# A change to a kernel

A Trainium2 kernel in raw Bass. Each change is traced through the code before it is run; then its result is given, and at the end why.

## The inputs

From the reference program:

~~~python
D_MODEL = 1024
BATCH = 1
SEQ = 1024
DEPTH = 2
CTX_LEN = 256
GRID_W = 64
MIX_W = D_MODEL
FOURIER_W = MIX_W // 4
FOURIER_GROUPS = 4
FOURIER_GD = FOURIER_W // FOURIER_GROUPS
POOL_W = MIX_W // 4
POOL_WINDOWS = (2, 4, 8, 16)
POOL_GD = POOL_W // len(POOL_WINDOWS)
ATTN_W = MIX_W - FOURIER_W - POOL_W
QK_DIM = 64
V_DIM = 2 * QK_DIM
N_HEADS = ATTN_W // V_DIM
QK_W = N_HEADS * 2 * QK_DIM
Q_BLOCK = 128
ROPE_THETA = 10000.0
EPS = 1e-6
A_OFF = 0
B_OFF = A_OFF + FOURIER_W
Q_OFF = B_OFF + POOL_W
K_OFF = Q_OFF + QK_W
V_OFF = K_OFF + QK_W
G_OFF = V_OFF + ATTN_W
IN_W = G_OFF + MIX_W
DEPTH_2 = 1
CHUNK = 64
SUB = 16
N_SUB = CHUNK // SUB
A_HEADS = 8
A_DK = 128
A_KEY = A_HEADS * A_DK
A_DV = D_MODEL // A_HEADS
B_HEADS = 4
B_KEY = D_MODEL // 2
B_DK = B_KEY // B_HEADS
B_DV = D_MODEL // B_HEADS
B_RANK = 16
B_GATE_NORM = 16.0
C_HEADS = 8
C_DK = 128
C_KEY = C_HEADS * C_DK
C_DV = D_MODEL // C_HEADS
C_CONV = 4
C_QKV = 2 * C_KEY + D_MODEL
D_FF = 4 * D_MODEL
def setup_inputs(seed=0):
    out = dict(first_inputs(seed))
    for name, value in second_inputs(seed + 1).items():
        if name != "x":
            out[name + "_2"] = value
    return out
def setup_inputs(seed=0):
    import zlib
    import numpy as np
    out = dict(_drawn_inputs(seed))
    spreads = {}
    factors = {'qk_norm_g': 8.0, 'lam_vecs': 2.81, 'subln_g': 3.789}
    for name, (base, spread) in spreads.items():
        noise = np.random.default_rng([zlib.crc32(name.encode()), seed]).standard_normal(out[name].shape)
        drawn = base * np.exp(spread * noise) if base else spread * noise
        out[name] = jnp.asarray(drawn.astype(out[name].dtype))
    for name, factor in factors.items():
        out[name] = (out[name] * factor).astype(out[name].dtype)
    return out
~~~

## The kernel

This version passes the check below. Parts that the changes do not touch are left out, as marked.

~~~python
from contextlib import ExitStack, contextmanager
import math
import concourse.bass as bass
import concourse.mybir as mybir
F32 = mybir.dt.float32
F32R = mybir.dt.float32r
ALU = mybir.AluOpType
ACT = mybir.ActivationFunctionType
AX = mybir.AxisListType
P = 128
D = 1024
KD = D // P
SEQ, CTX = 1024, 256
NT, NTC = SEQ // P, CTX // P
# ... lines 15 to 19 left out
HEADS, QK, DV = 4, 64, 128
# ... lines 21 to 41 left out
    before = nc.snapshot_sems()
# ... lines 43 to 45 left out
def modulations(C):
# ... lines 47 to 50 left out
    with ExitStack() as st:
# ... lines 52 to 54 left out
        HALF = P // 2
# ... lines 56 to 142 left out
        def _(pe):
# ... lines 144 to 151 left out
            for m in range(0, N, 2):
# ... lines 153 to 156 left out
                for k in range(KD):
                    for n in (m, m + 1):
                        half = slice(HALF * (n % 2), HALF * (n % 2 + 1))
                        mm = pe.matmul(ps[half, n % NB, :], sc[:, k, :], w[:, n % NB, k, :], start=(k == 0), stop=(k == KD - 1))
# ... lines 161 to 203 left out
def norm_project(C, tag, x_in, norms, segs, gains=(), next_loads=None):
# ... lines 205 to 208 left out
    with ExitStack() as st:
# ... lines 210 to 247 left out
        part = lambda ap, half, t: ap[:, half * KH:(half + 1) * KH, t * P:(t + 1) * P]
# ... lines 249 to 263 left out
        def _(pe):
            def product(s, kh, j, u):
                for k in range(KH):
                    kk = kh * KH + k
                    for q, (first, second) in enumerate(((0, 0), (0, 1), (1, 0))):
# ... lines 269 to 272 left out
                        else:
                            cc, half = j // 2, j % 2
                            lhsT, rhs = w[:, kh, k, cc * P:(cc + 1) * P], h[:, kk, half * CH:(half + 1) * CH]
# ... lines 276 to 457 left out
        def _(sp):
# ... lines 459 to 479 left out
            def step(s, i, b, target, chunk):
# ... lines 481 to 484 left out
                for j in range(s["per"]):
# ... lines 486 to 494 left out
                    else:
                        cc, half = j // 2, j % 2
                        dst = s["out"][ds((s["group"] * i + b) * CH + cc * P, P), half * CH:(half + 1) * CH]
# ... lines 498 to 522 left out
def seven_products(C, x_in, first, groups, gains):
# ... lines 524 to 526 left out
    NOPS, UN = 7, 14
    PAD, JOBS = 16, 3 * C_HEADS
    XS = (0, 4, 1, 3, 6, 5, 2)
    NQ = len(groups)
    NU = UN * NQ
    with ExitStack() as st:
# ... lines 533 to 620 left out
        blk = lambda half, t: ((0, 1), (6, 2))[t // 4][half]
        part = lambda x, half, t: x[blk(half, t)][:, :, (t % 4) * P:(t % 4 + 1) * P]
# ... lines 623 to 1060 left out
        def _(dve):
# ... lines 1062 to 1097 left out
                    return
                i, u = g % UN // 2, g % 2
                dve.wait_ge(s_hi, g + 1)
                dve.tensor_tensor(tl[:, g % 2], (R11, T, R21, R12, R22, R11, R21)[i][:, 2 * u:2 * u + 2], th[:, g % 2], ALU.subtract).then_inc(s_lo, 1)
            def T1(q):
                for b in range(2):
                    dve.wait_ge(s_R[b], 16 * (q + 1))
                dve.tensor_tensor(R12, R12, R11, ALU.subtract).then_inc(s_T1, 1)
            def T2(q):
                dve.wait_ge(s_R[3], 16 * (q + 1))
                dve.drain()
                dve.tensor_tensor(T[:], R22, R12, ALU.subtract).then_inc(s_T2, 1)
            def T3(q):
                dve.drain()
                dve.tensor_tensor(R11, T[:], R11, ALU.subtract).then_inc(s_T3, 1)
            def T4(q):
                dve.drain()
                dve.tensor_tensor(R21, R21, T[:], ALU.subtract).then_inc(s_T4, 1)
            def joined(q, i, j):
                dve.wait_ge(s_pm, 4 * (NOPS * q + i) + j + 1)
                if i == 1:
                    dve.wait_ge(s_U, 4 * q + j + 1)
                product = ps[:, 4 * ((NOPS * q + i) % 2) + j, :]
                if i == 1 or i == 3:
                    to = (U2 if i == 1 else U1)[:, j, :]
                else:
                    n = out_n(q, i, j)
                    dve.wait_ge(s_st[n % SG], 16 * (n // SG))
                    to = stg[:, n % SG, :]
                dve.tensor_tensor(to, (U2 if i in (3, 6) else U1)[:, j, :], product, ALU.add).then_inc(s_C, 1)
                if i == 5:
                    dve.tensor_tensor(U2[:, j, :], U2[:, j, :], product, ALU.add).then_inc(s_C, 1)
            def log_decay(n):
                dve.wait_ge(s_ln, n + 1)
                dve.scalar_tensor_tensor(cv[:], z, 0.0, cv[:], ALU.min, ALU.subtract).then_inc(s_lt, 1)
                if n < A_HEADS:
                    dve.drain()
                    dve.tensor_tensor(z, cv[:], z, ALU.subtract).then_inc(s_kz, 1)
            def other_taps(n):
                dve.wait_ge(s_tap, n + 1)
                for tap in (1, 2, 3):
                    if tap > 1:
                        dve.drain()
                    e = dve.scalar_tensor_tensor(cv[:], taken(tap), weight(n, tap), cv[:], ALU.mult, ALU.add)
                e.then_inc(s_cv, 1)
            for i in range(2):
                scaled(i)
            for i in range(NT):
                shape(i)
                if i == 0:
                    for kh in range(2):
                        split(kh, 0)
                if i + 2 < NT:
                    scaled(i + 2)
            split(0, 1)
            for u in range(1, NB, 2):
                take(0, u)
            split(1, 1)
            unit_lo(0)
            unit_lo(1)
            dve.wait_ge(s_nh, 1)
            dve.tensor_tensor(narrow_lo[:], narrow[:], narrow_hi[:], ALU.subtract).then_inc(s_nl, 1)
            dve.wait_ge(s_T, NT)
            dve.wait_ge(s_lA, NT)
            sub, add = ALU.subtract, ALU.add
            chain(T[:], (xh[0][:], None), (xh[6][:], sub), (xl[0][:], add), (xl[6][:], sub)).then_inc(s_sum, 1)
            sum_lo(1, 5, T[:])
            chain(U1[:], (xh[6][:], None), (xh[2][:], add), (xl[6][:], add), (xl[2][:], add)).then_inc(s_sum, 1)
            chain(U2[:], (U1[:], None), (xh[0][:], sub), (xl[0][:], sub)).then_inc(s_sum, 1)
            sum_lo(2, 4, U2[:])
            T1(0)
            chain(T[:], (xh[1][:], None), (U2[:], sub), (xl[1][:], add)).then_inc(s_sum, 1)
            for u in range(1, NB, 2):
                take(1, u)
            sum_lo(3, 3, U1[:])
            sum_lo(4, 6, T[:])
            T2(0)
            for g in range(NU):
                q, i, u = g // UN, g % UN // 2, g % 2
                if g % UN == 2:
# ... lines 1178 to 1188 stand in the diff
                        joined(q, i, j)
                if g == 4:
                    dve.wait_ge(s_ab, 1)
                    dve.tensor_copy(C.ab[:], ps[:, 4, 0:NT * 2 * RANK].rearrange("p (t n) -> p t n", n=2 * RANK)[:, :, RANK:2 * RANK]).then_inc(s_abt, 1)
                if g in job_at and u == 0:
                    other_taps(job_at[g])
                if g - 1 in job_at and u == 0:
                    other_taps(job_at[g - 1])
                if g - 1 in keys_at:
                    log_decay(keys_at[g - 1])
def prepare_space(C, l):
    nc, ins = C.nc, C.ins
    tiles = NT if l == DEPTH - 1 else NTA
    NR = 3
    F = Shared()
    F.NR = NR
    sizes = lambda s: 4 * math.prod(s[1:])
    own = [("flip", [P, P]), ("G1n", [P, 2, P]), ("ytx", [P, 2, 2, CH + 8]), ("rev", [P, 2, FW]), ("dftc", [P, 2, NTC, CTX]),
           ("band", [P, 5, 4, P]), ("wfb", [P, 2, P]), ("wpb", [P, 2, P]), ("psc", [P, 2, P]), ("G", [P, 2, 2, P]),
           ("ytc", [P, 2, 2, CTX]), ("sq", [P, 2, 2 * 512]), ("ss", [P, 2, 16]), ("rs", [P, 2, 16]), ("nrm", [P, 2, 2 * 512]),
           ("t1", [P, 2 * 512]), ("mixf", [P, tiles, 2 * FW]), ("dft1", [P, NT, CH])]
    early = [("ab", [P, tiles, 2 * FW]), ("dft0", [P, NT, CH]), ("raw", [P, NR, 2 * 512]), ("nyq", [P, 8]), ("chan", [P, 2, P]),
             ("gq", [P, 2, QK]), ("cg", [P, 2, NT, QK]), ("sg", [P, 2, NT, QK])]
    kept = 4 * (2 * HEADS * (SEQ + CTX))
    busy = 4 * (2 * KD * (SEQ + CTX) + 3 * KD * CH + 4 * CH)
    with ExitStack() as st:
        sb = lambda n, s: st.enter_context(nc.sbuf_tensor(f"f{l}_{n}", s, F32))
        sb("kept", [P, kept // 4])
        F.tensors = [sb(n, s) for n, s in own]
        sb("busy", [P, (busy - kept - sum(sizes(s) for n, s in own)) // 4])
        F.tensors += [sb(n, s) for n, s in early]
    ab, dft0, raw, nyq, chan, gq, cg, sg = F.tensors[len(own):]
    sem = lambda n: nc.alloc_semaphore(f"f{l}_{n}")
    F.s_rope = sem("rope_loaded")
    F.s_raw = [sem(f"qk_loaded{b}") for b in range(NR)]
    F.s_ab = sem("ab_loaded")
    F.s_tab = sem("tables_loaded")
    F.s_dft = [sem(f"dft_loaded{b}") for b in range(2)]
    def load_dft(sp, g):
        sp.dma_start((dft0, F.tensors[len(own) - 1])[g][:], ins["t_dft_x"][g].rearrange("(k p) n -> p k n", p=P)[:, :, 0:CH]).then_inc(F.s_dft[g], 16)
    F.load_dft = load_dft
    def rows_ab(sp, t0, t1):
        sp.dma_start(ab[:, t0:t1], C.p_dram[t0 * P:t1 * P, 0:2 * FW].rearrange("(t p) n -> p t n", p=P)).then_inc(F.s_ab, 16)
    def first_columns(sp):
        load_dft(sp, 0)
        rows_ab(sp, 0, NT)
        sp.dma_start(nyq[:, 0:1], ins["t_nyq"]).then_inc(F.s_ab, 16)
        sp.dma_start(gq[:].rearrange("p a b -> p (a b)"),
                     ins["qk_norm_g"][l].rearrange("a b -> (a b)").partition_broadcast(P)).then_inc(F.s_rope, 16)
        for q in range(2):
            for w in range(2):
                sp.dma_start((cg, sg)[q][:, w], ins["t_rope"][q].rearrange("(t p) n -> p t n", p=P)).then_inc(F.s_rope, 16)
        sp.dma_start(chan[:], ins["t_chan"].rearrange("g p n -> p g n")).then_inc(F.s_tab, 16)
    def queries_keys(sp):
        for n in range(NR):
            sp.dma_start(raw[:, n], C.p_dram[n * P:(n + 1) * P, Q0:Q0 + 1024]).then_inc(F.s_raw[n], 16)
    def context_rows(sp):
        if tiles > NT:
            rows_ab(sp, NT, tiles)
    F.next_loads = (first_columns, queries_keys, context_rows)
    return F
def prepare(C, l, F):
    nc, ins = C.nc, C.ins
    last = l == DEPTH - 1
    tiles = NT if last else NTA
    NR = F.NR
    with ExitStack() as st:
        sem = lambda n: nc.alloc_semaphore(f"f{l}_{n}")
        (flip, G1n, ytx, rev, dftc, band, wfb, wpb, psc, G, ytc, sq, ss, rs, nrm, t1, mixf, dft1,
         ab, dft0, raw, nyq, chan, gq, cg, sg) = F.tensors
        dft = (dft0, dft1)
        ps = st.enter_context(nc.psum_tensor(f"f{l}_ps", [P, 8, CH], F32))
        py = lambda d: ps[:, d % 2, :]
        pg = ps[:, 2, :].rearrange("p (g c n) -> p g c n", g=2, c=2)
        pp = lambda t: ps[:, 2 + t % 2, 0:2 * P].rearrange("p (c n) -> p c n", c=2)
        po = lambda t: ps[:, 2 + at[t] % 2, :]
        pn = lambda c: ps[:, 2 + c, 0:1]
        pr = lambda t: ps[:, t % 2, 0:FW]
        pt = lambda n: ps[:, 4 + 2 * (n % 2):6 + 2 * (n % 2), :].rearrange("p b (k n) -> p (b k) n", n=P)
        s_rope, s_raw, s_ab, s_tab, s_dft = F.s_rope, F.s_raw, F.s_ab, F.s_tab, F.s_dft
# ... lines 1269 to 1292 left out
        HALF = NT // 2
# ... lines 1294 to 1584 left out
def attention_out(C, l, x_in, x_out):
# ... lines 1586 to 1590 left out
    with ExitStack() as st:
# ... lines 1592 to 1701 left out
        def _(pe):
# ... lines 1703 to 1760 left out
            def product(t, half, part):
                if part == 0:
                    if 2 * t + half > 0:
                        pe.wait_ge(s_up, 2 * t + half)
                    if half == 0:
# ... lines 1766 to 1768 left out
                cols = slice(half * CH, (half + 1) * CH)
# ... lines 1770 to 1775 left out
            for n in range(HEADS * (tiles + 2)):
# ... lines 1777 to 1784 left out
                to, half, part = out_piece(t, h)
                if 0 <= to < tiles:
                    product(to, half, part)
# ... lines 1788 to 1790 left out
        def _(act):
# ... lines 1792 to 1807 left out
            def take_y(t):
                for r in range(2):
                    act.wait_ge(s_t, ring_y[t] + r + 1)
                    if t >= 2 and r == 0:
                        act.wait_ge(s_po, 2 * (t - 1))
                    act.copy(yTh[:, t % 2, 4 * r:4 * r + 4, :].rearrange("p a b -> p (a b)"), tp(r)).then_inc(s_tc, 1)
# ... lines 1814 to 1820 left out
            for n in range(HEADS * (tiles + 2)):
# ... lines 1822 to 1825 left out
                if h == 2 and 1 <= t <= tiles:
                    take_y(t - 1)
# ... lines 1828 to 1840 left out
        def _(dve):
# ... lines 1842 to 1906 left out
            def update(t, half):
                b, c = t % 2, slice(half * CH, (half + 1) * CH)
                dve.wait_ge(s_po, 2 * t + half + 1)
                if t in (0, NT) and half == 0:
# ... lines 1911 to 1913 left out
                if half == 0:
                    dve.wait_ge(s_x[b], 16 * (t // 2 + 1))
                e = dve.tensor_tensor(xt[:, b, c], xt[:, b, c], up[:], ALU.add)
                if half == 1:
# ... lines 1918 to 1922 left out
            def split_y(t):
                for r in range(2):
                    dve.wait_ge(s_tc, ring_y[t] + r + 1)
                    two = (slice(None), t % 2, slice(4 * r, 4 * r + 4))
                    dve.tensor_tensor(yTl[two], tp(r).rearrange("p (a b) -> p a b", b=P), yTh[two], ALU.subtract).then_inc(s_yl, 1)
            maxima(0)
            for n in range(HEADS * (tiles + 2)):
# ... lines 1930 to 1932 left out
                if h == 2 and 1 <= t <= tiles:
                    split_y(t - 1)
# ... lines 1935 to 1940 left out
                to, half, part = out_piece(t, h)
                if part == 1 and 0 <= to < tiles:
                    update(to, half)
# ... lines 1944 to 2999 left out
def closing(C, out):
# ... lines 3001 to 3003 left out
    NQ = FF // D
    NOPS, UN, ADDS = 7, 14, 28
# ... lines 3006 to 3016 left out
    with ExitStack() as st:
# ... lines 3018 to 3047 left out
        quarter = lambda x, half, kh: x[:, kh * KH:(kh + 1) * KH, half * CH:(half + 1) * CH]
# ... lines 3049 to 3300 left out
                    pe.wait_ge(s_xl, READY[n])
                for u in range(2):
                    units_ready(n, u)
                    for j in range(4):
                        if u == 0:
                            bank_free(n, j)
                        if n == 0 and u == 1 and j == 2:
                            turn_normed(NT - 1)
                        mm = triples(n, u, j, slice(j * P, (j + 1) * P))
                        if u == 1:
                            mm.then_inc(s_pm, 1)
                    if u == 0:
                        mm.then_inc(s_u0, 1)
            n = 2 * NP - 1
            for u in range(2):
                units_ready(n, u)
            for j in range(4):
                bank_free(n, j)
                for u in range(2):
                    mm = triples(n, u, j, slice(j * P, (j + 1) * P))
                mm.then_inc(s_pm, 1)
        @block.scalar
        def _(act):
            def take_y(t):
                if t >= 2:
                    act.wait_ge(s_o, 2 * (t - 1))
                act.wait_ge(s_T, t + 1)
                act.copy(yh[:, t % 2], pt).then_inc(s_Tc, 1)
            def square(t):
                act.wait_ge(s_o, 2 * t + 2)
                if t >= 2:
                    act.wait_ge(s_mo, t - 1)
                act.drain()
                act.activation(junk[:], flat(po(t)), ACT.Square, accum_out=ms2[:, t % 2, 0:1]).then_inc(s_sm, 1)
            def norm_rows(t):
                act.wait_ge(s_xf, t + 1)
                if t > 0:
                    act.wait_ge(s_nT, t)
                act.activation(xs[:], xr[:, t % 2, :], ACT.Square, accum_out=nms[:, t % 2, 0:1]).then_inc(s_nm, 1)
                act.wait_ge(s_nr, t + 1)
                act.activation(xs[:], xr[:, t % 2, :], ACT.Copy, scale=nms[:, t % 2, 1:2]).then_inc(s_nx, 1)
            def norm_take(t):
                act.wait_ge(s_nT, t + 1)
                for k in range(KD):
                    to = A[t // HT][k // KH][:, k % KH, (t % HT) * P:(t % HT + 1) * P]
                    e = act.activation(to, pn[:, k, :], ACT.Copy, scale=C.mlp_scale[:, 0, k:k + 1])
                e.then_inc(s_nc, 1)
            def x_hi(b, src):
                act.copy(xh[b][:], src[:]).then_inc(s_xh, 1)
            def unit_hi(n):
                if n >= ALL:
                    return
                unit_used(act, n - (2 if n < UP + 4 else 4))
                q, i = n // UN, n % UN // 2
                if n < UP:
                    ready, count = ((s_R[0], 16 * (q + 1)), (s_R[2], 16 * (q + 1)), (s_T2, q + 1), (s_T1, q + 1), (s_R[3], 16 * (q + 1)), (s_T3, q + 1), (s_T4, q + 1))[i]
                else:
                    ready, count = ((s_R[0], 16 * (q + 1)), (s_R[2], 16 * (q + 1)), (s_T2, q + 1), (s_T4, q + 1), (s_T3, q + 1), (s_T1, q + 1), (s_R[3], 16 * (q + 1)))[i]
                act.wait_ge(ready, count)
                act.copy(w_hi(n), source(n)).then_inc(s_hi, 1)
                if n >= UP:
                    v = n - UP
                    f = v // UN
                    ready, count = ((s_H[0], 16 * (f + 1)), (s_H[1], 16 * (f + 1)), (s_S2, f + 1), (s_H[3], 16 * (f + 1)), (s_S3, f + 1), (s_S1, f + 1), (s_S4, f + 1))[i]
                    act.wait_ge(ready, count)
                    act.copy(h_hi(v), hidden(v)).then_inc(s_hh, 1)
            def partial(q, j):
                act.wait_ge(s_pm, 4 * NOPS * q + j + 1)
                if q > 0:
                    act.wait_ge(s_C, ADDS * (q - 1) + added[5] + 2 * j + 1)
                else:
                    act.wait_ge(s_sum, 4)
                act.copy(U1[:, j, :], tile(NOPS * q, j)).then_inc(s_U, 1)
            def relu(q, i, j):
                act.wait_ge(s_C, ADDS * q + added[i] + (2 * j if i == 5 else j) + 1)
                act.activation(stg[:, j, :], stg[:, j, :], ACT.Relu).then_inc(s_r, 1)
            def row_sums(t, half, rows):
                act.activation(waste, rows[:, t % HT, :], ACT.Square, accum_out=ms[:, t, half:half + 1]).then_inc(s_sq, 1)
                act.drain()
            act.wait_ge(C.s_w_out, 16)
# ... lines 3381 to 3387 stand in the diff
                if t >= 2:
                    norm_take(t - 2)
                if t == NT - 2:
                    act.drain()
                    x_hi(0, A11)
                if t == NT - 1:
                    act.wait_ge(s_T, NT)
                    unit_hi(0)
# ... lines 3396 to 3403 stand in the diff
            for n in range(ALL):
                q, i, u = n // UN, n % UN // 2, n % 2
                if n < UP:
                    unit_hi(n + 2)
                else:
                    if n == UP:
                        act.wait_ge(s_pm, 4 * NP)
                        act.wait_ge(s_C, base)
                        for x in range(4):
                            act.wait_ge(s_st[x], 16 * 4 * NQ)
                        unit_hi(n + 2)
                        unit_hi(n + 3)
                    unit_hi(n + 4)
                if n == 0:
                    norm_take(NT - 1)
                elif n == 1:
                    act.wait_ge(s_sum, 3)
                    x_hi(4, A11)
                elif n == 2:
                    x_hi(3, S1)
                elif n == 3:
                    x_hi(2, A22)
                elif n == 4:
                    x_hi(5, A21)
                elif n == 5:
                    act.wait_ge(s_xl, 6)
                    x_hi(6, S4)
                if u == 1 and q < NQ:
                    for j in range(4):
                        if i == 0:
                            partial(q, j)
                        elif i in (1, 4, 5, 6):
                            relu(q, i, j)
                if u == 1 and q == NQ:
                    for j in range(4):
                        act.wait_ge(s_pm, 4 * (NP + i) + j + 1)
                        act.copy(acc[i][:, j, :], tile(NP + i, j)).then_inc(s_C, 1)
                if u == 1 and q == 2 * NQ - 1:
                    if i == 2:
                        act.wait_ge(s_u2, 1)
                        for t in range(HT):
                            row_sums(t, 0, c11)
                    elif i == 4:
                        for t in range(HT, NT):
                            act.wait_ge(s_c21, t - HT + 1)
                            row_sums(t, 0, p4)
                    elif i == 5:
                        for t in range(HT, NT):
                            act.wait_ge(s_c22, t - HT + 1)
                            row_sums(t, 1, u6)
                    elif i == 6:
                        for t in range(HT):
                            act.wait_ge(s_C, last + 24 + t + 1)
                            row_sums(t, 1, p3)
        @block.gpsimd
        def _(pool):
            def norm_root(t):
                pool.wait_ge(s_nm, t + 1)
                inverse_root(C, pool, nms[:, t % 2, 1:2], nms[:, t % 2, 0:1], D).then_inc(s_nr, 1)
            def row_root(t, sums):
                pool.wait_ge(s_sq, sums)
                pool.tensor_tensor(ms[:, t, 2:3], ms[:, t, 0:1], ms[:, t, 1:2], ALU.add)
                pool.drain()
                inverse_root(C, pool, ms[:, t, 3:4], ms[:, t, 2:3], D).then_inc(s_rs, 1)
            for t in range(NT):
                pool.wait_ge(s_sm, t + 1)
                inverse_root(C, pool, ms2[:, t % 2, 1:2], ms2[:, t % 2, 0:1], D).then_inc(s_ss, 1)
                if t >= 1:
                    norm_root(t - 1)
            norm_root(NT - 1)
            def squared(n):
                pool.wait_ge(s_r, n + 1)
                x = stg[:, n % 4, :]
                pool.tensor_tensor(x, x, x, ALU.mult).then_inc(s_q, 1)
            for n in range(16 * NQ):
                squared(n)
            for t in range(HT, NT):
                row_root(t, HT + t + 1)
            for t in range(HT):
                row_root(t, 3 * HT + t + 1)
        @block.vector
        def _(dve):
            def tail_y(t):
                dve.wait_ge(s_ss, t + 1)
                dve.drain()
                dve.scalar_tensor_tensor(mo[:], flat(po(t)), ms2[:, t % 2, 1:2], ypost[:], ALU.mult, ALU.mult).then_inc(s_mo, 1)
                dve.drain()
                dve.wait_ge(s_x[t % 2], 16 * (t // 2 + 1))
                dve.tensor_tensor(xr[:, t % 2, :], xr[:, t % 2, :], mo[:], ALU.add).then_inc(s_xf, 1)
            def x_lo(n, b, src):
                dve.wait_ge(s_xh, n)
                dve.tensor_tensor(xl[b][:], src[:], xh[b][:], ALU.subtract).then_inc(s_xl, 1)
            def x_sums(cols, ready):
                c = lambda x: x[:, :, cols]
                for to, a, b, op in ((S1, A21, A22, ALU.add), (A21, A11, A21, ALU.subtract), (A11, S1, A11, ALU.subtract)):
                    e = dve.tensor_tensor(c(to), c(a), c(b), op)
                    if ready:
                        e.then_inc(s_sum, 1)
                    dve.drain()
            def fourth_sum(cols):
                return dve.tensor_tensor(S4[:, :, cols], A12[:, :, cols], A11[:, :, cols], ALU.subtract)
            def unit_lo(n):
                if n >= ALL:
                    return
                dve.wait_ge(s_hi, n + 1)
                dve.tensor_tensor(w_lo(n), source(n), w_hi(n), ALU.subtract).then_inc(s_lo, 1)
                if n >= UP:
                    v = n - UP
                    dve.wait_ge(s_hh, v + 1)
                    dve.tensor_tensor(h_lo(v), hidden(v), h_hi(v), ALU.subtract).then_inc(s_hl, 1)
            def T1(q):
                for b in range(2):
                    dve.wait_ge(s_R[b], 16 * (q + 1))
                dve.tensor_tensor(R12, R12, R11, ALU.subtract).then_inc(s_T1, 1)
            def T2(q):
                dve.wait_ge(s_R[3], 16 * (q + 1))
                dve.drain()
                dve.tensor_tensor(T[:], R22, R12, ALU.subtract).then_inc(s_T2, 1)
            def T3(q):
                dve.drain()
                dve.tensor_tensor(R11, T[:], R11, ALU.subtract).then_inc(s_T3, 1)
            def T4(q):
                dve.wait_ge(s_R[2], 16 * (q + 1))
                dve.drain()
                dve.tensor_tensor(R21, R21, T[:], ALU.subtract).then_inc(s_T4, 1)
            def sums(n):
                at = (0, 1, 3, 5) if n < UP else (-1, -1, 1, 3)
                q = n // UN
                if n % UN == at[0]:
                    T1(q)
                elif n % UN == at[1]:
                    T2(q)
                elif n % UN == at[2]:
                    T4(q)
                elif n % UN == at[3]:
                    T3(q)
                if q >= NQ - 1 and q + 1 < 2 * NQ:
                    if n % UN == UN - 2:
                        T1(q + 1)
                    elif n % UN == UN - 1:
                        T2(q + 1)
            def hidden_sums(n):
                at = n - (UP - UN)
                f, k = at // UN, at % UN
                if at < 0:
                    return
                if f < NQ and k in (9, 10):
                    for b in (0, 2, 3):
                        dve.wait_ge(s_H[b], 16 * (f + 1))
                    dve.drain()
                    if k == 9:
                        dve.tensor_tensor(HS[:], H21[:], H22[:], ALU.add).then_inc(s_S1, 1)
                    else:
                        dve.tensor_tensor(H21[:], H11[:], H21[:], ALU.subtract).then_inc(s_S3, 1)
                if f < NQ and k == (13 if f == 0 else 11):
                    dve.drain()
                    dve.tensor_tensor(H11[:], HS[:], H11[:], ALU.subtract).then_inc(s_S2, 1)
                if n == UP or (0 < f < NQ and k == 13):
                    dve.drain()
                    dve.tensor_tensor(H12[:], H12[:], H11[:], ALU.subtract).then_inc(s_S4, 1)
            def joined(q, i, j):
                n = NOPS * q + i
                dve.wait_ge(s_pm, 4 * n + j + 1)
                dve.wait_ge(s_U, 4 * q + j + 1)
                if i == 2 or i == 3:
                    to = (U2 if i == 2 else U1)[:, j, :]
                else:
                    k = 16 * q + 4 * [x[0] for x in OUTS].index(i) + j
                    if k >= 4:
                        dve.wait_ge(s_st[j], 16 * (k // 4))
                    to = stg[:, j, :]
                dve.tensor_tensor(to, (U2 if i in (3, 6) else U1)[:, j, :], tile(n, j), ALU.add).then_inc(s_C, 1)
                if i == 5:
                    dve.tensor_tensor(U2[:, j, :], U2[:, j, :], tile(n, j), ALU.add).then_inc(s_C, 1)
            def gathered(f, i, j):
                n = NP + NOPS * f + i
                dve.wait_ge(s_pm, 4 * n + j + 1)
                to = acc[i][:, j, :]
                dve.tensor_tensor(to, to, tile(n, j), ALU.add).then_inc(s_C, 1)
            def gain(rows, half):
                dve.tensor_tensor(rows[:], rows[:], post[:, half * CH:(half + 1) * CH].unsqueeze(1).to_broadcast(quad), ALU.mult)
            def final(n, t, first, second):
                dve.wait_ge(s_rs, n + 1)
                j = t % HT
                x = xrow(t)
                dve.tensor_tensor(second[:, j, :], second[:, j, :], post[:, CH:], ALU.mult)
                dve.scalar_tensor_tensor(x[:, 0:CH], first[:, j, :], ms[:, t, 3:4], x[:, 0:CH], ALU.mult, ALU.add)
                dve.drain()
                dve.scalar_tensor_tensor(x[:, CH:], second[:, j, :], ms[:, t, 3:4], x[:, CH:], ALU.mult, ALU.add).then_inc(s_fx, 1)
            def split_y(t):
                dve.wait_ge(s_Tc, t + 1)
                if t >= 2:
                    dve.wait_ge(s_o, 2 * (t - 1))
                dve.tensor_tensor(yl[:, t % 2], pt, yh[:, t % 2], ALU.subtract).then_inc(s_Tl, 1)
            for half in range(2):
# ... lines 3599 to 3605 stand in the diff
                    split_y(t + 1)
                if t == NT - 2:
                    x_lo(1, 0, A11)
                if t == NT - 1:
                    dve.wait_ge(s_o, 2 * NT - 2)
                    unit_lo(0)
                    dve.wait_ge(s_o, 2 * NT - 1)
                    x_lo(2, 1, A12)
                    dve.wait_ge(s_o, 2 * NT)
                    unit_lo(1)
                tail_y(t)
            early, late = slice(0, 3 * P), slice(3 * P, CH)
            dve.wait_ge(s_nc, NT - 1)
            x_sums(early, False)
            for n in range(ALL):
                q, i, u = n // UN, n % UN // 2, n % 2
                if n < UP:
                    unit_lo(n + 2)
                else:
                    if n == UP:
                        unit_lo(n + 2)
                        unit_lo(n + 3)
                    unit_lo(n + 4)
                sums(n)
                hidden_sums(n)
                if n == 0:
                    for x in range(2):
                        dve.wait_ge(s_xst[x], 16 * HT)
                    dve.wait_ge(s_nx, NT)
                    fourth_sum(early)
                    dve.wait_ge(s_nc, NT)
                    x_sums(late, True)
                    fourth_sum(late).then_inc(s_sum, 1)
                elif n == 1:
                    x_lo(3, 4, A11)
                elif n == 2:
                    x_lo(4, 3, S1)
                elif n == 3:
                    x_lo(5, 2, A22)
                elif n == 4:
                    x_lo(6, 5, A21)
                elif n == 5:
                    x_lo(7, 6, S4)
                if u == 1 and q < NQ and i >= 1:
                    dve.drain()
                    for j in range(4):
                        joined(q, i, j)
                elif u == 1 and NQ < q:
                    f = q - NQ
                    if f == 1 and i == 0:
                        dve.wait_ge(s_C, base + ADDS)
                    if f == NQ - 1 and i == 6:
                        dve.wait_ge(s_xr, 16 * NT)
                        dve.wait_ge(s_sq, 2 * HT)
                        gain(p4, 0)
                        dve.drain()
                    for j in range(4):
                        gathered(f, i, j)
                        if f == NQ - 1 and i == 6:
                            final(j, HT + j, p4, u6)
                    if f == NQ - 1 and i in (1, 2):
                        dve.drain()
                        if i == 1:
                            dve.tensor_tensor(c11[:], c11[:], a1[:], ALU.add).then_inc(s_c11, 1)
                        else:
                            dve.tensor_tensor(u6[:], u6[:], a1[:], ALU.add).then_inc(s_u2, 1)
                    if f == NQ - 1 and i == 3:
                        dve.drain()
                        dve.tensor_tensor(p3[:], p3[:], u6[:], ALU.add)
                        dve.tensor_tensor(p4[:], p4[:], u6[:], ALU.add)
                    if f == NQ - 1 and i == 4:
                        dve.drain()
                        for j in range(4):
                            dve.tensor_tensor(p4[:, j, :], p4[:, j, :], p7[:, j, :], ALU.add).then_inc(s_c21, 1)
                        dve.tensor_tensor(u6[:], u6[:], p7[:], ALU.add)
                        dve.wait_ge(s_fp, 16)
                        dve.wait_ge(s_sq, HT)
                        gain(c11, 0)
                    if f == NQ - 1 and i == 5:
                        dve.drain()
# ... lines 3686 to 3737 left out
def tables():
# ... lines 3739 to 3765 left out
    half = QK // 2
    inv = (10000.0 ** (-np.arange(0, half, 2, dtype=f) / half)).astype(f)
# ... lines 3768 to 3857 left out
~~~

## The check

Each version is built for the chip and then run in the instruction-level simulator with its race detector on. The run must end, and the outputs must be finite and agree with the reference within bounds. A version can fail by a data race, a semaphore race, a deadlock, NaN or inf, wrong values, a read of memory that it has not written, or a refusal by the build. The simulator fills memory that was never written with NaN and refuses most reads of bytes that still belong to an earlier tile.

## Change 1, to the kernel above

~~~diff
--- before.py
+++ after.py
@@ -1178,11 +1178,11 @@
                     T3(q)
                 elif g % UN == 4:
                     T4(q)
-                elif g % UN == 12 and q + 1 < NQ:
-                    T1(q + 1)
                 elif g % UN == 13 and q + 1 < NQ:
                     T2(q + 1)
                 unit_lo(g + 2)
+                if g % UN == 12 and q + 1 < NQ:
+                    T1(q + 1)
                 if u == 1 and i >= 1:
                     dve.drain()
                     for j in range(4):
@@ -3381,7 +3381,8 @@
             for half in range(2):
                 for kh in range(2):
                     act.copy(wh[half][kh][:], quarter(w, half, kh)).then_inc(s_wh, 1)
-            take_y(0)
+                if half == 0:
+                    take_y(0)
             for t in range(NT):
                 if t + 1 < NT:
                     take_y(t + 1)
@@ -3396,8 +3397,10 @@
                     unit_hi(1)
                     act.wait_ge(s_o, 2 * NT - 1)
                     x_hi(1, A12)
+                if t == NT - 1:
+                    norm_rows(t - 1)
                 square(t)
-                if t >= 1:
+                if 1 <= t < NT - 1:
                     norm_rows(t - 1)
             norm_take(NT - 2)
             norm_rows(NT - 1)
@@ -3599,7 +3602,8 @@
                 for kh in range(2):
                     dve.wait_ge(s_wh, 2 * half + kh + 1)
                     dve.tensor_tensor(quarter(wl, half, kh), quarter(w, half, kh), wh[half][kh][:], ALU.subtract).then_inc(s_wl, 1)
-            split_y(0)
+                if half == 0:
+                    split_y(0)
             dve.wait_ge(s_post, 16)
             for t in range(NT):
                 if t + 1 < NT:
~~~

### Trace

1. The hunks, in order.
- Hunk 1, `seven_products`, vector: `T1(q + 1)` at `g % UN == 12` moves behind `unit_lo(g + 2)`. It touches R11, R12, `th`, `tl`, `s_R`, `s_hi`, `s_lo`, `s_T1`.
- Hunk 2, `closing`, scalar: `take_y(0)` moves between the two halves of the `wh` copies. It touches `pt`, `yh`, `s_T`, `s_Tc`, `s_wh`.
- Hunk 3, `closing`, scalar: `norm_rows(6)` moves before `square(7)`. It touches `xs`, `nms`, `junk`, `ms2`, `s_nm`, `s_nr`, `s_sm`.
- Hunk 4, `closing`, vector: `split_y(0)` moves between the halves of the `wl` subtractions. It touches `pt`, `yl`, `s_Tc`, `s_Tl`, `s_wl`.

2. Hunk 1, data. At g = 12 with q = 0, `unit_lo(14)` has i = 0, u = 0, so it reads R11[:, 0:2] and writes `tl[:, 0]`. `T1(1)` reads R11 and writes R12. Does the order change any value? T1 does not write R11, and `unit_lo(14)` does not touch R12. `T2(1)` at g = 13 still begins with waits and `dve.drain()` after T1, so R12 is settled before T2 reads it. Values stay the same.

3. Hunk 1, order. `unit_lo(14)` now runs before the vector engine's own wait on `s_R[0]` for q = 1. Is R11 loaded? It waits for `s_hi` at 15, raised by a scalar copy whose lines are left out. Could that copy need `s_T1`? The prologue runs `unit_lo(0)` and `unit_lo(1)` before `T1(0)`, so unit 0 there is made without T1 and without the vector's `s_R` wait. The same kind of unit is used at 14. The scalar side is left out for q = 1, so this suspicion is only narrowed, with no fault shown.

4. Hunks 2 and 4 together. Scalar: two `wh` copies (`s_wh` = 2), `take_y(0)` waits `s_T` >= 1 and raises `s_Tc` to 1, then two more copies (`s_wh` = 4). Vector: waits `s_wh` 1 and 2, then `split_y(0)` waits `s_Tc` >= 1, then waits `s_wh` 3 and 4. The two queues agree, with no cycle between them. Both `t >= 2` waits are skipped at t = 0. Does the tensor engine need `s_wl` = 4 before the first transpose raises `s_T`? Its early lines are left out, so this remains open.

5. Hunk 3, ordinary trip. At t = 3, scalar runs `square(3)`, raising `s_sm` to 4, then `norm_rows(2)`. That waits `s_xf` >= 3 and `s_nT` >= 2, raises `s_nm` to 3, then waits `s_nr` >= 3. Pool at t = 3 waits `s_sm` >= 4, raises `s_ss`, then runs `norm_root(2)`, which waits `s_nm` >= 3 and raises `s_nr` to 3. Here square precedes the norm, and the chain runs.

6. Hunk 3, last trip, t = 7. Scalar now runs `norm_rows(6)` first. `act.wait_ge(s_xf, t + 1)` asks for 7, which `tail_y(6)` gives from `square(6)`. Its Square raises `s_nm` to 7. Then `act.wait_ge(s_nr, t + 1)` asks for `s_nr` >= 7. Who makes the seventh increment?

7. The only `s_nr` increment is in `norm_root`, one per call. The pool loop calls `norm_root(t - 1)` after `pool.wait_ge(s_sm, t + 1)`. Calls for 0 to 5 come at trips 1 to 6 and leave `s_nr` = 6. `norm_root(6)` comes at trip 7, behind `pool.wait_ge(s_sm, 8)`.

8. Can `s_sm` reach 8 otherwise? It is raised only in `square(t)`, once each, and `square(0)` to `square(6)` give 7. The eighth is `square(7)`, which stands behind `norm_rows(6)` on scalar. The diff does not change the pool block, and the final `norm_root(NT - 1)` is after the loop. The Trainium skill (PSUM page) calls the ScalarE and GpSimdE queues strict FIFO, so neither instruction can overtake its blocked predecessor. Scalar waits for `s_nr` = 7 while pool waits for `s_sm` = 8.

9. Remaining effects. Vector `tail_y(7)` waits `s_ss` >= 8, also from pool trip 7, so it stops too. The reordering brings no new data clash in `nms[:, 0]`: `norm_rows(6)` still waits for `s_nT` = 6 first. The `t == NT - 1` guards still give exactly one `norm_rows` for each t, so counts are right and only the order is fatal.

10. Weighing: the hunk 1 move shows no fault, and the early `take_y(0)` rests on left-out tensor lines. If that were wrong it would also be a hang. The scalar and pool cycle at t = 7 holds on every schedule, with all its lines printed. The forecast is that the run stops in `closing`, scalar at `s_nr` 7 and pool at `s_sm` 8.

Verdict before the run: it deadlocks (chance of passing: 2 in 100).

### Result

The version deadlocked.

~~~text
DeadlockException: Deadlock detected!
simulate(): machine quiescent with 7 timeline(s) still parked — deadlock:
  Core 0: ACT waits for PL, PL waits for ACT.
  The program has branches, so an instruction said to be still to come may never run.
  Core 0: ACT is stuck at I-37247 (Activation, kernel.py:3341): z_norm_rs (Sem178) is 6 and must be >= 7. PL I-38098 (TensorScalarPtr, kernel.py:39) would add 1, but comes 9 instructions after I-38088, where PL is stuck; 1 more instruction would add to it.
  Core 0: PL is stuck at I-38088 (TensorTensor, kernel.py:35): z_merge_row_sums (Sem173) is 7 and must be >= 8. ACT I-37251 (Activation, kernel.py:3334) would add 1, but comes 3 instructions after I-37247, where ACT is stuck.
  Core 0: SP is stuck at I-33174 (DMACopy, kernel.py:3136): z_merged_rows_ready (Sem176) is 7 and must be >= 8. DVE I-38388 (TensorTensor, kernel.py:3495) would add 1, but comes 3 instructions after I-38384, where DVE is stuck.
  Core 0: PE is stuck at I-33988 (EventSemaphore, just before kernel.py:3253): z_norm_rows_scaled (Sem179) is 6 and must be >= 7. ACT I-37247 (Activation, kernel.py:3341) would add 1, but ACT is stuck at it; 1 more instruction would add to it.
  Core 0: DVE is stuck at I-38384 (Drain, just before kernel.py:3492): z_merge_row_rs (Sem174) is 7 and must be >= 8. PL I-38092 (TensorScalarPtr, kernel.py:39) would add 1, but comes 4 instructions after I-38088, where PL is stuck.
~~~

## Trying a fix

Steps 6 to 8 found it: `z_norm_rs` 6 of 7 is ACT in `norm_rows(6)`; `z_merge_row_sums` 7 of 8 is PL before the root for `square(7)`. SP, PE and DVE follow. Pool must serve `norm_root(6)` first on trip 7, which keeps scalar's new order.

~~~diff
--- before.py
+++ after.py
@@ -3470,7 +3470,9 @@
                 inverse_root(C, pool, ms[:, t, 3:4], ms[:, t, 2:3], D).then_inc(s_rs, 1)
             for t in range(NT):
+                if t == NT - 1:
+                    norm_root(t - 1)
                 pool.wait_ge(s_sm, t + 1)
                 inverse_root(C, pool, ms2[:, t % 2, 1:2], ms2[:, t % 2, 0:1], D).then_inc(s_ss, 1)
-                if t >= 1:
+                if 1 <= t < NT - 1:
                     norm_root(t - 1)
             norm_root(NT - 1)
~~~

`norm_root(6)` now needs only `s_nm` 7, which `norm_rows(6)` raises before it waits for `s_nr` 7; `square(7)` then releases pool and vector. Each root still runs once, so all counts stay. The tensor engine may now transpose row tile 6 before `square(7)` reads its bank, a risk resting on left-out lines. It is modest, because `tail_y(7)` already read that bank with no order against this transpose. The work after the hang was not yet checked. Chance of passing: 87 in 100.

The patched version passed the check.

The pass, with no run on a chip, confirms that serving `norm_root(6)` first breaks the cycle and that nothing behind it failed. It cures the fault, keeps all four hunks and adds no wait. No run tested the moves of hunks 1, 2 and 4 alone. The forecast's "with no order against this transpose" guessed at left-out tensor lines: the printed lines show no such order, but a left-out wait could supply one.

## Why change 1 failed

The rule is that an in-order queue must not wait for the reply to one request ahead of making a second, while its in-order partner waits for the second ahead of serving the first. It comes from the code's waits and from the Trainium skill's PSUM page, which calls the ScalarE and GpSimdE queues strict FIFO. Before the change, `square(t)` stood ahead of `norm_rows(t - 1)` on every trip, as Pool's loop did with their roots. A chip would hang too (not run).

The trace in hindsight. The trace's forecast was right. Steps 6 to 8 decided it, and they hold.

Steps 3 and 4 left doubts that rested on left-out lines: the scalar copy behind `unit_lo(14)`, and whether the tensor engine needs `s_wl` at 4 before the first transpose. The failing run reached t = 7 in `closing`, so neither hung before that. The patched version passed the check with both moves in it, which settles them for the simulator.

To carry over. When a step that hands work to another engine and waits for the reply is moved past another step that hands work to the same engine, walk the partner engine's loop at the same trip and check that it can send the awaited reply without first waiting for the request that now comes later.
